# A change to a kernel

A Trainium2 kernel in raw Bass for eight cores. Each change is traced through the code before it is run; then its result is given, and at the end why.

## The inputs

From the reference program:

~~~python
D_MODEL = 1024
BATCH = 8
SEQ = 2048
DEPTH = 1
D_MIX = D_MODEL
FOX_HEADS = 8
FOX_HEAD_DIM = 64
FOX_WIDTH = FOX_HEADS * FOX_HEAD_DIM
MLSTM_HEADS = 4
MLSTM_HEAD_DIM = 128
MLSTM_WIDTH = MLSTM_HEADS * MLSTM_HEAD_DIM
MLSTM_CONV = 4
MLSTM_CHUNK = 64
Q_BLOCK = 128
IN_COLS = 3 * FOX_WIDTH + FOX_HEADS + 3 * MLSTM_WIDTH + 2 * MLSTM_HEADS + MLSTM_WIDTH
D_FF = 2816
FFN_CONV = 3
N_MOD = 6
EPS = 1e-6
def setup_inputs(seed: int = 0) -> dict:
    key = jax.random.key(seed)
    ks = jax.random.split(key, 24)
    f32 = jnp.float32
    nrm = lambda k, shape: jax.random.normal(k, shape, f32)
    x = nrm(ks[0], (BATCH, SEQ, D_MODEL))
    c = nrm(ks[1], (BATCH, D_MODEL))
    w_ada = nrm(ks[2], (DEPTH, D_MODEL, N_MOD * D_MODEL)) * (0.5 * D_MODEL ** -0.5)
    b_ada = 0.02 * nrm(ks[3], (DEPTH, N_MOD * D_MODEL))
    g_pre_mix = 1.0 + 0.05 * nrm(ks[4], (DEPTH, D_MODEL))
    g_post_mix = 1.0 + 0.05 * nrm(ks[5], (DEPTH, D_MODEL))
    w_in = nrm(ks[6], (DEPTH, D_MODEL, IN_COLS)) * D_MODEL ** -0.5
    b_gate = jnp.concatenate([
        3.0 + 0.5 * nrm(ks[7], (DEPTH, FOX_HEADS)),
        0.1 * nrm(ks[8], (DEPTH, MLSTM_HEADS)),
        3.0 + 0.5 * nrm(ks[9], (DEPTH, MLSTM_HEADS))],
        axis=-1)
    mlstm_conv_w = nrm(ks[10], (DEPTH, MLSTM_CONV, 2 * MLSTM_WIDTH)) * MLSTM_CONV ** -0.5
    mlstm_conv_b = 0.02 * nrm(ks[11], (DEPTH, 2 * MLSTM_WIDTH))
    g_mlstm_head = 1.0 + 0.05 * nrm(ks[12], (DEPTH, MLSTM_WIDTH))
    w_out = nrm(ks[13], (DEPTH, D_MIX, D_MODEL)) * D_MIX ** -0.5
    g_pre_ffn = 1.0 + 0.05 * nrm(ks[14], (DEPTH, D_MODEL))
    g_post_ffn = 1.0 + 0.05 * nrm(ks[15], (DEPTH, D_MODEL))
    w_up = nrm(ks[16], (DEPTH, D_MODEL, 2 * D_FF)) * D_MODEL ** -0.5
    ffn_conv_w = nrm(ks[17], (DEPTH, FFN_CONV, 2 * D_FF)) * FFN_CONV ** -0.5
    ffn_conv_b = 0.02 * nrm(ks[18], (DEPTH, 2 * D_FF))
    w_down = nrm(ks[19], (DEPTH, D_FF, D_MODEL)) * D_FF ** -0.5
    return {"x": x, "c": c, "w_ada": w_ada, "b_ada": b_ada, "g_pre_mix": g_pre_mix,
            "g_post_mix": g_post_mix, "w_in": w_in, "b_gate": b_gate, "mlstm_conv_w": mlstm_conv_w,
            "mlstm_conv_b": mlstm_conv_b, "g_mlstm_head": g_mlstm_head, "w_out": w_out,
            "g_pre_ffn": g_pre_ffn, "g_post_ffn": g_post_ffn, "w_up": w_up, "ffn_conv_w": ffn_conv_w,
            "ffn_conv_b": ffn_conv_b, "w_down": w_down}
~~~

## The kernel

This version passes the check below. Parts that the changes do not touch are left out, as marked.

~~~python
import math
from contextlib import ExitStack
import numpy as np
import concourse.bass as bass
import concourse.mybir as mybir
from concourse.bass_utils import run_bass_kernel_spmd
F32 = mybir.dt.float32
BF16 = mybir.dt.bfloat16
AF = mybir.ActivationFunctionType
ALU = mybir.AluOpType
NCORES = 8
SEQ = 2048
DM = 1024
# ... lines 14 to 19 stand in the diff
C_GOM = 64
C_GPF = 72
C_GOF = 80
C_MCW = 88
C_MCB = 120
C_GMH = 128
C_FCW = 132
C_FCB = 264
C_BG = 308
NSM = 324
def build_nc(debug_taps=False):
    nc = bass.Bass("TRN2", target_bir_lowering=False)
    d_xT = nc.dram_tensor("xT", [DM, SEQ], F32, kind="ExternalInput").ap()
    d_x = nc.dram_tensor("x", [SEQ, DM], F32, kind="ExternalInput").ap()
    d_wfm = nc.dram_tensor("wfm", [16 * 128, 1024], F32, kind="ExternalInput").ap()
    d_wtm = nc.dram_tensor("wtm", [128, 8 * 1024], F32, kind="ExternalInput").ap()
    d_gmh = nc.dram_tensor("gmh", [1, 512], F32, kind="ExternalInput")
# ... lines 37 to 41 left out
    d_smalls = nc.dram_tensor("smalls", [128, NSM], F32, kind="ExternalInput").ap()
    d_consts = nc.dram_tensor("consts", [128, 512], F32, kind="ExternalInput").ap()
    d_out = nc.dram_tensor("out", [SEQ, DM], F32, kind="ExternalOutput").ap()
    d_bc = nc.dram_tensor("bcs", [4, 1024], F32)
    d_x1 = nc.dram_tensor("x1s", [SEQ, DM], F32).ap()
    pe, act, dve, pool, sp = nc.tensor, nc.scalar, nc.vector, nc.gpsimd, nc.sync
    def xblk(d, blk):
        return d.rearrange("(c p) t -> p c t", p=128)[:, :, blk * 512:(blk + 1) * 512]
    with ExitStack() as st:
        def sem(name):
            return st.enter_context(nc.semaphore(name))
        def sbt(stack, name, F, dt):
            return stack.enter_context(nc.sbuf_tensor("sb_" + name, [128, F], dt))
        def AP(t, F, off, dims, p0=0, npart=128):
            return bass.AP(t, p0 * F + off, [[F, npart]] + [list(d) for d in dims])
        PSALL = st.enter_context(nc.psum_tensor("ps", [128, 4096], F32))
        PS = [PSALL[:, i * 512:(i + 1) * 512] for i in range(8)]
        smalls = sbt(st, "smalls", NSM, F32)
        cf = sbt(st, "cf", 512, F32)
# ... lines 61 to 64 left out
        modT = sbt(st, "modT", 48, F32)
        der = sbt(st, "der", 32, F32)
        BIGA = sbt(st, "BIGA", 8 * 2048, BF16)
        AR = sbt(st, "AR", 8 * 2048, BF16)
        kcol = sbt(st, "kcol", 4, F32)
        BCE = sbt(st, "BCE", 1024, F32)
        ident_f = cf[:, 0:128]
        tri_f = cf[:, 128:256]
        ones_f = cf[:, 256:384]
# ... lines 74 to 77 left out
        s_const = sem("pool_constants")
        s_small = sem("dma_smalls")
        s_cf = sem("dma_cf")
# ... lines 81 to 83 left out
        s_modps = sem("pe_mod")
        s_mod = sem("dve_mod")
        s_der = sem("dve_der")
        s_der2 = sem("dve_der2")
        stages = [0]
        def end_stage():
            stages[0] += 1
            for e in (pe, act, dve, pool, sp):
# ... lines 92 to 96 left out
        def pool_mod(s):
            j = MODJ[s]
            if s >= 4:
                pool.wait_ge(s_modps, s - 3)
            pool.dma_start(out=WA[s % 4][:], in_=d_wada[j * 128:(j + 1) * 128, :]).then_inc(s_wa[s % 4], 16)
        def pe_mod(s, bank):
            pe.wait_ge(s_wa[s % 4], 16 * (s // 4 + 1))
            if s >= 2:
                pe.wait_ge(s_mod, s - 1)
            for kc in range(8):
                i = pe.matmul(PS[bank][:, 0:1], WA[s % 4][:, kc * 128:(kc + 1) * 128], cs_bf[:, kc:kc + 1],
                              start=(kc == 0), stop=(kc == 7))
            i.then_inc(s_modps, 1)
        def dve_mod(s, bank):
            j = MODJ[s]
            dve.wait_ge(s_modps, s + 1)
            dve.tensor_tensor(modT[:, j:j + 1], PS[bank][:, 0:1],
                              smalls[:, C_BADA + j:C_BADA + j + 1], ALU.add).then_inc(s_mod, 1)
        with ExitStack() as phB:
            OT = sbt(phB, "OT", 8 * 2048, BF16)
            CS = sbt(phB, "CS", 256, F32)
            AI = sbt(phB, "AI", 64, F32)
            FW = sbt(phB, "FW", 12416, BF16)
            OTF = OT[:].bitcast(F32)
            XB = [OTF[:, i * 4096:(i + 1) * 4096] for i in range(2)]
            WTM = FW[:, 0:8192]
            WM = [FW[:, 8192 + i * 1024: 8192 + (i + 1) * 1024] for i in range(4)]
# ... lines 124 to 129 stand in the diff
                ch = 8 + n % 8
                pool.dma_start(out=WM[n % 4], in_=d_wfm[ch * 128:(ch + 1) * 128, :]).then_inc(s_wm[n % 4], 16)
            with ExitStack() as ph:
                WA = [sbt(ph, f"wa{i}", 1024, BF16) for i in range(4)]
                GT = sbt(ph, "GT", 256, F32)
                GX = sbt(ph, "GX", 256, F32)
                SPc = sbt(ph, "SPc", 256, F32)
                OFFS = sbt(ph, "OFFS", 17 * 16, F32)
                MID = sbt(ph, "MID", 128, F32)
                BIASF = sbt(ph, "BIASF", 1024, F32)
                QK = sbt(ph, "QKf", 4 * 2048, BF16)
                QZ = AR
                VA = sbt(ph, "VA", 16 * 1024, BF16)
                s_xb = [sem(f"dma_xb{i}") for i in range(2)]
                s_sq = sem("act_sqA")
                s_ssum = sem("pe_ssumA")
                s_ln = sem("act_lnA")
                s_rstd = sem("act_rstdA")
                s_xn = sem("dve_xnA")
# ... lines 149 to 155 stand in the diff
                s_k = sem("dve_k")
                s_vps = sem("pe_v")
                s_va = sem("act_va")
                s_vd = sem("dve_va")
                s_gps = sem("pe_gates")
                s_g = sem("dve_gate_steps")
                s_ga = sem("act_gate_steps")
                s_gcum = sem("pe_gate_sums")
                s_s = sem("pe_scores")
                s_exp = sem("act_p")
                s_o = sem("pe_o")
                s_rd = sem("dve_recip")
                s_on = sem("dve_o")
                LA = 3
# ... lines 170 to 176 stand in the diff
                    WTV = FW[:, 8192:12416]
# ... lines 178 to 183 stand in the diff
                    pool.memset(kcol[:, 2:3], 1.0).then_inc(s_const, 1)
                    for s in range(4):
                        pool_mod(s)
                    pool.memset(onesD[:], 2.0 ** -10).then_inc(s_const, 1)
# ... lines 188 to 218 stand in the diff
                        i = pe.matmul(PS[4 + blk % 2], onesD[:, :], SQ[:, kc * 512:(kc + 1) * 512],
                                      start=(kc == 0), stop=(kc == 7))
                    i.then_inc(s_ssum, 1)
                def pe_bank(n):
                    if n >= 4:
                        blk, s = (n - 4) // 12, (n - 4) % 12
                        if s >= 8:
                            pe.wait_ge(s_vd, 4 * blk + s - 7)
                        elif s % 2 == 0:
                            pe.wait_ge(s_k, 4 * blk + s // 2 + 1)
                        else:
                            pe.wait_ge(s_qz, 2 * (4 * blk + s // 2 + 1))
                    return PS[n % 4]
                def pe_proj(blk, s):
                    bank = pe_bank(12 * blk + s)
                    if s < 8:
                        ch = s // 2 + (4 if s % 2 == 0 else 0)
                        if blk == 0:
                            pe.wait_ge(s_w[ch], 16)
# ... lines 238 to 243 left out
                    else:
                        tt = blk * 4 + s - 8
                        if tt == 0:
                            pe.wait_ge(s_wtv, 16)
                        for kc in range(8):
                            i = pe.matmul(bank, BIGA[:, kc * 2048 + tt * 128: kc * 2048 + (tt + 1) * 128],
                                          WTV[:, kc * 528: kc * 528 + 512], start=(kc == 0), stop=(kc == 7))
                        i.then_inc(s_vps, 1)
                def pe_gates(blk):
                    if blk == 0:
                        pe.wait_ge(s_mod, 16)
                    for tt in range(blk * 4, blk * 4 + 4):
                        for kc in range(8):
                            i = pe.matmul(PS[6][:, tt * 16:(tt + 1) * 16],
                                          BIGA[:, kc * 2048 + tt * 128: kc * 2048 + (tt + 1) * 128],
                                          WTV[:, kc * 528 + 512: kc * 528 + 528], start=(kc == 0), stop=(kc == 7))
                    i.then_inc(s_gps, 1)
                def pe_f():
# ... lines 262 to 268 stand in the diff
                        if blk == 3:
                            pe.wait_ge(s_h, 8 * (blk + 1))
                            pe_gates(3)
                        for s in range(12):
                            pe_proj(blk, s)
                            if blk < 3 and s == 2:
                                pe_ssum(blk + 1)
                            if blk == 3 and s == 2:
                                pe.wait_ge(s_cf, 16)
                                pe.wait_ge(s_ga, 2)
                                pe.wait_ge(s_g, 1)
                                pe.matmul(PS[6][:, 0:256], tri_f, SPc[:, 0:256], start=True, stop=True)
                                pe.matmul(PS[7][:, 0:256], ones_f, SPc[:, 0:256], start=True, stop=True).then_inc(s_gcum, 1)
                        if blk < 3:
                            pe_gates(blk)
                    pe.wait_ge(s_k, 16)
# ... lines 285 to 288 left out
                    for idx in range(len(items) + LA):
                        if idx < len(items):
                            h, qb, j = items[idx]
# ... lines 292 to 295 left out
                            if idx >= 4:
                                pe.wait_ge(s_exp, idx - 3)
                            i = pe.matmul(PS[idx % 4][:, 0:nq],
                                          QK[:, (h // 2) * 2048 + j * 128: (h // 2) * 2048 + (j + 1) * 128],
                                          QZ[:, h * 2048 + q0: h * 2048 + q0 + nq], start=True, stop=(not diag))
                            if diag:
                                i = pe.matmul(PS[idx % 4][:, 0:128], ident_b, trineg_b, start=False, stop=True)
                            i.then_inc(s_s, 1)
                        if idx >= LA:
                            ib = idx - LA
                            h, qb, j = items[ib]
                            last = (j == 2 * qb + 1)
                            nq = 128 if last else 256
                            oc0 = 128 if last else 0
                            pe.wait_ge(s_exp, ib + 1)
                            if j == 0 and h * 8 + qb >= 2:
                                pe.wait_ge(s_on, h * 8 + qb - 1)
                            i = pe.matmul(PS[4 + (qb % 2)][:, oc0:oc0 + nq],
                                          VA[:, (j * 8 + h) * 128:(j * 8 + h + 1) * 128], PT[ib % 4][:, 0:nq],
                                          start=(j == 0), stop=last)
# ... lines 316 to 324 stand in the diff
                        act.wait_ge(s_ssum, blk)
                    act.activation(SQ[:, 0:4096], XB[blk % 2], AF.Square).then_inc(s_sq, 1)
                def act_rstd(blk):
                    act.wait_ge(s_ssum, blk + 1)
                    if blk:
                        act.wait_ge(s_xn, 8 * blk)
                    act.activation(RSTD[:, 0:512], PS[4 + blk % 2], AF.Ln, bias=kcol[:, 0:1]).then_inc(s_ln, 1)
                    act.wait_ge(s_ln, blk + 1)
                    act.activation(RSTD[:, 0:512], RSTD[:, 0:512], AF.Exp, scale=-0.5).then_inc(s_rstd, 1)
                def act_q(blk, ch):
                    bank = PS[(12 * blk + 2 * ch + 1) % 4]
                    act.wait_ge(s_qps, 4 * blk + ch + 1)
                    for hh in range(2):
                        hq = 2 * ch + hh
                        act.activation(QZ[hh * 64:(hh + 1) * 64, hq * 2048 + blk * 512: hq * 2048 + (blk + 1) * 512],
                                       bank[hh * 64:(hh + 1) * 64, :], AF.Identity, scale=0.125).then_inc(s_qz, 1)
                def act_f():
                    act.wait_ge(s_small, 16)
                    act.activation(cs_bf[:], smalls[:, C_C:C_C + 8], AF.Silu).then_inc(s_cs, 1)
# ... lines 344 to 350 stand in the diff
                        else:
                            act.wait_ge(s_g, 2)
                            act.activation(SPc[:, 0:256], GX[:, 0:256], AF.Exp, scale=-1.0).then_inc(s_ga, 1)
                            act.wait_ge(s_ga, 1)
                            act.activation(SPc[:, 0:256], SPc[:, 0:256], AF.Ln, bias=kcol[:, 2:3]).then_inc(s_ga, 1)
                        act_q(blk, 0)
                        if blk < 3:
                            act_rstd(blk + 1)
                        for ch in range(1, 4):
                            act_q(blk, ch)
                        for tt in range(blk * 4, blk * 4 + 4):
                            act.wait_ge(s_vps, tt + 1)
                            act.activation(AP(VA, 16384, tt * 1024, [[256, 4], [1, 64]]),
                                           AP(PSALL, 4096, (tt % 4) * 512, [[128, 4], [1, 64]]), AF.Copy).then_inc(s_va, 1)
                    act.wait_ge(s_g, G_END)
                    for idx in range(len(items)):
                        h, qb, j = items[idx]
                        nq = 128 if j == 2 * qb + 1 else 256
                        bcol = j * 64 + qb * 8 + h
                        act.wait_ge(s_s, idx + 1)
                        act.activation(PT[idx % 4][:, 0:nq], PS[idx % 4][:, 0:nq], AF.Exp,
                                       bias=BIASF[:, bcol:bcol + 1]).then_inc(s_exp, 1)
                def dve_xn(blk, c):
                    dve.wait_ge(s_rstd, blk + 1)
                    xs = XB[blk % 2][:, c * 512:(c + 1) * 512]
                    dve.tensor_tensor(xs, xs, RSTD[:, 0:512], ALU.mult).then_inc(s_xn, 1)
                def dve_h(blk, c):
                    dve.wait_ge(s_xn, blk * 8 + c + 1)
                    dve.tensor_scalar(hblk(c, blk), XB[blk % 2][:, c * 512:(c + 1) * 512], der[:, c:c + 1], modT[:, c:c + 1],
                                      ALU.mult, ALU.add).then_inc(s_h, 1)
                def dve_norm(blk, c):
                    if c < 8:
                        dve_xn(blk, c)
# ... lines 384 to 389 left out
                def dve_vcopy(tt):
                    dve.wait_ge(s_va, tt + 1)
                    dve.tensor_copy(AP(VA, 16384, tt * 1024 + 128 + 64, [[256, 4], [1, 64]]),
                                    AP(PSALL, 4096, (tt % 4) * 512 + 64, [[128, 4], [1, 64]])).then_inc(s_vd, 1)
                def dve_gates1():
# ... lines 395 to 397 left out
                    dve.tensor_tensor(AP(GX, 256, 0, [[16, 16], [1, 16]]), AP(GT, 256, 0, [[16, 16], [1, 16]]),
                                      AP(smalls, NSM, C_BG, [[0, 16], [1, 16]]), ALU.add).then_inc(s_g, 1)
                    dve.memset(OFFS[:, 0:16], 0.0).then_inc(s_g, 1)
                def dve_gates2():
                    dve.wait_ge(s_gcum, 1)
                    for j in range(16):
                        dve.wait_ge(s_g, 3 + j)
                        dve.tensor_tensor(OFFS[:, (j + 1) * 16:(j + 2) * 16], PS[7][:, j * 16:(j + 1) * 16],
                                          OFFS[:, j * 16:(j + 1) * 16], ALU.add).then_inc(s_g, 1)
                    dve.wait_ge(s_g, 19)
                    dve.tensor_tensor(AP(MID, 128, 0, [[16, 8], [1, 16]]), AP(OFFS, 272, 0, [[32, 8], [1, 16]]),
                                      AP(OFFS, 272, 32, [[32, 8], [1, 16]]), ALU.add).then_inc(s_g, 1)
                    dve.tensor_tensor(CS[:, 0:256], PS[6][:, 0:256], OFFS[:, 0:256], ALU.add).then_inc(s_g, 1)
                    dve.wait_ge(s_g, 20)
                    dve.tensor_scalar(MID[:, 0:128], MID[:, 0:128], 0.5, None, ALU.mult).then_inc(s_g, 1)
                def dve_gates3():
                    dve.wait_ge(s_g, 22)
                    for j in range(16):
                        dve.tensor_tensor(AP(BIASF, 1024, j * 64, [[8, 8], [1, 8]]),
                                          AP(CS, 256, j * 16, [[0, 8], [1, 8]]),
                                          AP(MID, 128, 0, [[16, 8], [1, 8]]), ALU.subtract).then_inc(s_g, 1)
# ... lines 419 to 439 stand in the diff
                        dve_h(0, c)
                    for blk in range(4):
                        if blk == 3:
                            dve_gates1()
                        dve_kcopy(blk, 0)
                        dve_kcopy(blk, 1)
                        if blk < 3:
                            dve_norm(blk + 1, 0)
                            dve_norm(blk + 1, 1)
                            dve_kcopy(blk, 2)
                            dve_norm(blk + 1, 2)
                            dve_norm(blk + 1, 3)
                            dve_kcopy(blk, 3)
                            for u in range(4):
                                dve_norm(blk + 1, 4 + u)
                                dve_vcopy(blk * 4 + u)
# ... lines 456 to 458 left out
                            dve_kcopy(blk, 2)
                            dve_kcopy(blk, 3)
                            dve_gates3()
                            for u in range(4):
                                dve_vcopy(blk * 4 + u)
                            dve_gates4()
                    for idx in range(len(items) + LA):
                        if idx >= LA:
                            h, qb, j = items[idx - LA]
                            c, p0, rd, bn = h // 2, (h % 2) * 64, qb % 2, h * 8 + qb
                            if j == 2 * qb + 1:
                                dve.wait_ge(s_o, bn + 1)
                                dve.reciprocal(RD[rd][p0:p0 + 64, 0:256],
                                               PS[4 + rd][64 - p0:128 - p0, 0:256]).then_inc(s_rd, 1)
                                dve.wait_ge(s_rd, bn + 1)
                                dve.tensor_tensor(OT[p0:p0 + 64, c * 2048 + qb * 256: c * 2048 + (qb + 1) * 256],
# ... lines 475 to 486 stand in the diff
                act_f()
                dve_f()
                end_stage()
            WOR = sbt(phB, "WOR", 8192, BF16)
            WO = WOR
# ... lines 492 to 498 stand in the diff
                ACM = [WORF[:, i * 1024:(i + 1) * 1024] for i in range(3)]
                SIG = [WORF[:, 3072 + i * 512: 3584 + i * 512] for i in range(2)]
                TAILS = sbt(ph, "tails", 8 * 3, F32)
                GMB = sbt(ph, "gmb", 512, F32)
                GP = sbt(ph, "GP", 8 * 512, BF16)
                V = [sbt(ph, f"Vm{i}", 516, BF16) for i in range(3)]
                WK = [sbt(ph, f"WK{i}", 512, F32) for i in range(2)]
                P = [sbt(ph, f"Pm{i}", 512, BF16) for i in range(2)]
                KT = [sbt(ph, f"KT{i}", 512, BF16) for i in range(2)]
                VW = [sbt(ph, f"VW{i}", 516, BF16) for i in range(2)]
                SQ4 = [sbt(ph, f"SQ4_{i}", 516, F32) for i in range(2)]
                Y = [sbt(ph, f"Ym{i}", 512, BF16) for i in range(2)]
                CT = sbt(ph, "CT", 516, F32)
                CD = sbt(ph, "CDm", 516, F32)
                CB = [sbt(ph, f"CBm{i}", 516, BF16) for i in range(2)]
                A0 = sbt(ph, "A0", 129, F32)
                RWP = [sbt(ph, f"RWP{i}", 100, F32) for i in range(2)]
# ... lines 516 to 558 left out
                def bc4(t, F, c, inner):
                    return AP(t, F, c, [[1, 4], [0, inner]])
                def h129(ap):
                    return ap.rearrange("p (h l) -> p h l", h=4)
                def num_ap(off, n):
                    return AP(PSALL, 4096, 4 * 512 + off, [[512, 2], [129, 2], [1, n]])
# ... lines 565 to 570 left out
                def pool_m():
# ... lines 572 to 576 left out
                    for i in range(3):
                        pool.memset(AP(V[i], 516, 128, [[129, 4], [1, 1]]), 1.0).then_inc(s_cinit, 1)
                    for half in range(2):
                        for i in range(8):
# ... lines 581 to 587 left out
                            pool.tensor_scalar(sg, sg, 0.5, 0.5, ALU.mult, ALU.add).then_inc(s_sg, 1)
# ... lines 589 to 591 left out
                            pool.tensor_tensor(GP[:, i * 512:(i + 1) * 512], sg, GMB[:], ALU.mult).then_inc(s_gp, 1)
# ... lines 593 to 601 left out
                        for c in range(half * 8, half * 8 + 8):
                            if c == 0:
                                pool_wk(0)
                            if c < 15:
                                pool_wk(c + 1)
                                if c:
                                    pool.wait_ge(s_ct, c)
                                    pool.wait_ge(s_cb2, c)
                                pool.tensor_tensor(h129(CD[:]), h129(CT[:]), bc4(GE, 256, DECAY + (c + 1) * 4, 129),
                                                   ALU.mult).then_inc(s_cd, 1)
                                pool.wait_ge(s_mv, c + 1)
                                if c >= 2:
                                    pool.wait_ge(s_dl, c - 1)
                                pool.tensor_tensor(h129(VW[c % 2][:]), h129(V[c % 3][:]), bc4(GE, 256, WGN + c * 4, 129),
                                                   ALU.mult).then_inc(s_vw, 1)
                def pool_wk(c):
                    if c >= 2:
                        pool.wait_ge(s_p, c - 1)
                    pool.tensor_tensor(h4(WK[c % 2][:]), AP(cf, 512, 128, [[0, 4], [1, 128]]), bc4(GE, 256, WG + c * 4, 128),
# ... lines 621 to 630 stand in the diff
                    half, p = n // 8, n % 2
                    pe.wait_ge(s_wm[n % 4], 16 * (n // 4 + 1))
                    if n >= 2:
                        pe.wait_ge(s_mtap, tapcum(n - 1))
                    if n == 8:
                        pe.wait_ge(s_mv, 8)
                        pe.wait_ge(s_p, 8)
                    if n == 9:
                        pe.wait_ge(s_kt, 8)
                        pe.wait_ge(s_ot, 8)
                    for b2 in range(2):
                        for kc in range(8):
                            i = pe.matmul(PS[2 * p + b2], WM[n % 4][:, kc * 128:(kc + 1) * 128], hblk(kc, 2 * half + b2),
                                          start=(kc == 0), stop=(kc == 7))
                    i.then_inc(s_mps, 1)
                def pe_o(t):
                    if t >= 2:
# ... lines 648 to 671 left out
                def pe_m():
                    for half in range(2):
                        c0 = half * 8
                        for i8 in range(8):
                            pe_qk(c0 + i8)
                            if half == 1 and i8 == 0:
                                pe_yt(7)
                            if half == 0 or i8 >= 1:
                                pe_o(c0 + i8 - (1 if half else 0))
# ... lines 681 to 695 left out
                        pe_v(c0)
                        for c in range(c0, c0 + 8):
# ... lines 698 to 711 left out
                            if c + 1 < c0 + 8:
# ... lines 713 to 738 left out
                            if c > c0:
                                pe_yt(c - 1)
                    pe_yt(15)
                def act_conv(n):
                    p, ch = n % 2, n % 8
                    act.wait_ge(s_mps, n + 1)
# ... lines 745 to 748 left out
                    act.activation(ACM[n % 3], PSALL[:, 1024 * p: 1024 * (p + 1)], AF.Identity,
                                   bias=smalls[:, C_MCB + ch: C_MCB + ch + 1],
                                   scale=smalls[:, C_MCW + ch * 4 + 3: C_MCW + ch * 4 + 4]).then_inc(s_macc, 1)
# ... lines 752 to 761 left out
                def act_v(c):
# ... lines 763 to 765 left out
                    act.activation(AP(V[c % 3], 516, 0, [[129, 4], [1, 128]]), h4(PS[0]), AF.Copy).then_inc(s_mv, 1)
# ... lines 767 to 779 left out
                def act_ot(c):
                    act.wait_ge(s_ytp, c + 1)
                    act.activation(AP(OT, 16384, 4 * 2048 + c * 128, [[2048, 4], [1, 128]]),
                                   h4(PS[3].bitcast(BF16)[:, 0:512]), AF.Copy).then_inc(s_ot, 1)
                def act_m():
                    for half in range(2):
                        c0 = half * 8
                        for i8 in range(8):
                            act_conv(c0 + i8)
                            if half == 1 and i8 == 0:
                                act_ot(7)
                            if half == 0 or i8 >= 1:
                                act_tanh(c0 + i8 - (1 if half else 0))
                            if i8:
                                act_silu(c0 + i8 - 1)
                        if half == 1:
                            act_tanh(15)
                        act_silu(c0 + 7)
# ... lines 798 to 803 left out
                        act_v(c0)
                        for c in range(c0, c0 + 8):
                            if c > c0:
# ... lines 807 to 811 left out
                            if c > c0:
                                act_r(c - 1)
                            if c + 1 < c0 + 8:
                                act_v(c + 1)
                            if c >= c0 + 2:
                                act_ot(c - 2)
                            act_sq(c)
                        if half == 0:
                            act_cb(c0 + 7)
                        act_r(c0 + 7)
                        act_ot(c0 + 6)
                    act_ot(15)
                def dve_taps(n):
# ... lines 825 to 827 left out
                    for k in range(1, 4):
                        wcol = smalls[:, C_MCW + ch * 4 + 3 - k: C_MCW + ch * 4 + 4 - k]
                        if k > 1:
                            dve.wait_ge(s_mtap, tapcum(n) + (k - 1) * (2 if half else 1))
                        dve.scalar_tensor_tensor(acc[:, k:1024], PSALL[:, base: base + 1024 - k], wcol, acc[:, k:1024],
                                                 ALU.mult, ALU.add).then_inc(s_mtap, 1)
                        if half:
                            dve.scalar_tensor_tensor(acc[:, 0:k], TAILS[:, ch * 3 + 3 - k: ch * 3 + 3], wcol, acc[:, 0:k],
                                                     ALU.mult, ALU.add).then_inc(s_mtap, 1)
# ... lines 837 to 841 left out
                def dve_g_b():
# ... lines 843 to 845 left out
                    for k in range(4):
                        src, dst, sh = RWP[k % 2], RWP[(k + 1) % 2], 4 * 2 ** k
                        dve.wait_ge(s_gcd, 3 + k)
                        dve.tensor_tensor(dst[0:1, 36:100], src[0:1, 36:100], src[0:1, 36 - sh:100 - sh],
                                          ALU.max).then_inc(s_gcd, 1)
                def dve_g_c():
# ... lines 852 to 856 left out
                    dve.tensor_tensor(GARG[:, 128:192].rearrange("p (c h) -> p c h", h=4),
                                      AP(CS, 256, 12, [[16, 16], [1, 4]]), AP(MB, 68, 4, [[4, 16], [1, 4]]),
# ... lines 859 to 862 left out
                def dve_norm_m(c):
# ... lines 864 to 866 left out
                    dve.tensor_reduce(SSQ[:, c4], sq[:, :, 0:128], mybir.AxisListType.X, ALU.add).then_inc(s_ssq, 1)
                    dve.scalar_tensor_tensor(E2[:, c4], AP(SQ4[c % 2], 516, 128, [[129, 4]]), 128.0 * EPS,
                                             GE[:, FLOOR + c * 4: FLOOR + c * 4 + 4], ALU.mult, ALU.max).then_inc(s_e2, 1)
                    dve.wait_ge(s_ssq, c + 1)
                    dve.wait_ge(s_e2, c + 1)
                    dve.tensor_tensor(RR[:, c4], SSQ[:, c4], E2[:, c4], ALU.add).then_inc(s_tt, 1)
                def dve_state(c):
                    dve.wait_ge(s_dl, c + 1)
                    dve.wait_ge(s_cd, c + 1)
                    dve.tensor_tensor(CT[:].rearrange("p (b l) -> p b l", b=2), CD[:].rearrange("p (b l) -> p b l", b=2),
                                      AP(PSALL, 4096, 6 * 512, [[512, 2], [1, 258]]), ALU.add).then_inc(s_ct, 1)
                def dve_y(c):
# ... lines 879 to 882 left out
                    for h in range(4):
                        dve.scalar_tensor_tensor(Y[c % 2][:, h * 128:(h + 1) * 128], hcol(4, h)[:, 0:128],
                                                 RR[:, c * 4 + h: c * 4 + h + 1],
                                                 GP[:, (c % 8) * 512 + h * 128: (c % 8) * 512 + (h + 1) * 128],
                                                 ALU.mult, ALU.mult).then_inc(s_ym, 1)
                def dve_m():
                    for half in range(2):
                        c0 = half * 8
                        for i8 in range(8):
                            dve_taps(c0 + i8)
# ... lines 893 to 899 left out
                        for c in range(c0, c0 + 8):
                            if c > c0:
# ... lines 902 to 904 left out
                            dve.tensor_tensor(P[c % 2][:], PS[1], WK[c % 2][:], ALU.mult).then_inc(s_p, 1)
                            if c > c0:
                                dve_y(c - 1)
                            dve_norm_m(c)
                        if half == 0:
                            dve_state(c0 + 7)
                        dve_y(c0 + 7)
# ... lines 912 to 929 left out
            with ExitStack() as ph:
# ... lines 931 to 954 left out
                def pool_c():
# ... lines 956 to 958 left out
                    for t in range(0, 16, 2):
# ... lines 960 to 962 left out
                        pool.tensor_tensor(HB[t % 3][:], H0[t % 2][:], BC[2][:], ALU.add).then_inc(s_hbp, 1)
                def sp_c():
                    for t in range(16):
                        if t >= 4:
                            sp.wait_ge(s_x1, t - 3)
                        sp.dma_start(out=XT[t % 4][:], in_=tile_rows(d_x, t)).then_inc(s_xt[t % 4], 16)
                        if t >= 4:
                            sp.dma_start(out=tile_rows(d_x1, t - 4), in_=X1[(t - 4) % 3][:]).then_inc(s_xs[(t - 4) % 3], 16)
                    for t in range(12, 16):
                        sp.wait_ge(s_x1, t + 1)
                        sp.dma_start(out=tile_rows(d_x1, t), in_=X1[t % 3][:]).then_inc(s_xs[t % 3], 16)
                    sp.wait_ge(s_xs[0], 16 * 6)
                    sp.wait_ge(s_xs[1], 16 * 5)
                    sp.wait_ge(s_xs[2], 16 * 5)
# ... lines 977 to 1002 left out
                def act_c():
                    for t in range(16 + 3):
# ... lines 1005 to 1020 left out
                        if t >= 3:
                            act.wait_ge(s_tp, t - 2)
                            act.activation(AP(BIGA, 16384, (t - 3) * 128, [[2048, 8], [1, 128]]),
                                           PS[6 + (t - 3) % 2].bitcast(BF16), AF.Copy).then_inc(s_ht, 1)
                def dve_c():
                    for t in range(16 + 1):
                        if t < 16:
# ... lines 1028 to 1032 left out
                            dve.scalar_tensor_tensor(X1[t % 3][:], PSALL[:, 1024 * (t % 3): 1024 * (t % 3 + 1)],
                                                     SS[:, 32 + t: 33 + t], BC[0][:], ALU.mult, ALU.mult).then_inc(s_xm, 1)
                            dve.wait_ge(s_xm, t + 1)
                            dve.wait_ge(s_xt[t % 4], 16 * (t // 4 + 1))
                            dve.tensor_tensor(X1[t % 3][:], X1[t % 3][:], XT[t % 4][:], ALU.add).then_inc(s_x1, 1)
                        if t >= 1:
# ... lines 1039 to 1042 left out
                            dve.scalar_tensor_tensor(H0[u % 2][:], X1[u % 3][:], SS[:, 48 + u: 49 + u], BC[1][:], ALU.mult,
                                                     ALU.mult).then_inc(s_h0, 1)
                            if u % 2 == 1:
# ... lines 1046 to 1048 left out
                                dve.tensor_tensor(HB[u % 3][:], H0[u % 2][:], BC[2][:], ALU.add).then_inc(s_hbd, 1)
# ... lines 1050 to 1054 left out
        with ExitStack() as ph:
# ... lines 1056 to 1058 left out
            with ExitStack() as ph2:
# ... lines 1060 to 1063 left out
                def pool_u():
# ... lines 1065 to 1070 left out
                    for i in range(22):
# ... lines 1072 to 1080 left out
                        pool.tensor_tensor(G[:, i * 2048:(i + 1) * 2048], ACC[(2 * i) % 3][:, 0:2048],
                                           ACC[(2 * i + 1) % 3][:, 0:2048], ALU.mult).then_inc(s_gg, 1)
# ... lines 1083 to 1095 left out
                def act_acc(w, hf):
# ... lines 1097 to 1100 left out
                    act.activation(ACC[w % 3][:, hf * 1024:(hf + 1) * 1024], PSALL[:, o + hf * 1024: o + (hf + 1) * 1024],
                                   AF.Identity, bias=smalls[:, C_FCB + ch: C_FCB + ch + 1],
                                   scale=smalls[:, C_FCW + ch * 3 + 2: C_FCW + ch * 3 + 3]).then_inc(s_acc, 1)
# ... lines 1104 to 1112 left out
                def dve_u():
                    for w in range(44):
                        ch, o = up_chunk(w), 2048 * (w % 2)
                        for hf in range(2):
                            dve.wait_ge(s_acc, 2 * w + hf + 1)
                            for tap in (1, 0):
# ... lines 1119 to 1122 left out
                                dve.scalar_tensor_tensor(
                                    ACC[w % 3][:, lo:hi], PSALL[:, o + lo - sh: o + hi - sh],
                                    smalls[:, C_FCW + ch * 3 + tap: C_FCW + ch * 3 + tap + 1], ACC[w % 3][:, lo:hi],
                                    ALU.mult, ALU.add).then_inc(s_tap, 1)
# ... lines 1127 to 1130 left out
            with ExitStack() as ph2:
# ... lines 1132 to 1144 left out
                def sp_store(t):
                    sp.wait_ge(s_xo, t + 1)
                    sp.dma_start(out=d_out[t * 128:(t + 1) * 128, :], in_=Y[t % 2]).then_inc(s_out[t % 2], 16)
                def sp_e():
                    sp.wait_ge(s_ups, 4 * 44)
                    for t in range(16):
                        if t >= 3:
                            sp_store(t - 3)
                        sp.dma_start(out=XT[t % 3], in_=d_x1[t * 128:(t + 1) * 128, :]).then_inc(s_xl[t % 3], 16)
                    for t in range(13, 16):
                        sp_store(t)
                    sp.wait_ge(s_out[0], 16 * 8)
                    sp.wait_ge(s_out[1], 16 * 8)
# ... lines 1158 to 1188 left out
                def dve_e():
                    for t in range(16):
# ... lines 1191 to 1193 left out
                        dve.scalar_tensor_tensor(Y[t % 2], PSALL[:, 1024 * (t % 4): 1024 * (t % 4 + 1)],
                                                 SS[:, 16 + t: 17 + t], BCE[:], ALU.mult, ALU.mult).then_inc(s_y, 1)
                        dve.wait_ge(s_y, t + 1)
                        dve.wait_ge(s_xl[t % 3], 16 * (t // 3 + 1))
                        dve.tensor_tensor(Y[t % 2], Y[t % 2], XT[t % 3], ALU.add).then_inc(s_xo, 1)
# ... lines 1199 to 1211 left out
def _prep(inputs):
# ... lines 1213 to 1228 left out
    sm[:, C_GOM:C_GOM + 8] = _vec(f("g_post_mix")[0])
    sm[:, C_GPF:C_GPF + 8] = _vec(f("g_pre_ffn")[0])
    sm[:, C_GOF:C_GOF + 8] = _vec(f("g_post_ffn")[0])
# ... lines 1232 to 1249 left out
    for b in range(NCORES):
        smb = sm.copy()
        smb[:, C_C:C_C + 8] = _vec(c[b])
        in_maps.append({"xT": np.ascontiguousarray(x[b].T), "x": np.ascontiguousarray(x[b]), "wfm": wfm, "wtm": wtm, "gmh": gmh, "wtv": wtv, "wout": wout,
                        "wup": wup, "wdown": wdown, "wada": wada, "smalls": smb, "consts": consts})
# ... lines 1255 to 1263 left out
~~~

## The check

Each version is built for the chip and then run in the instruction-level simulator with its race detector on. The run must end, and the outputs must be finite and agree with the reference within bounds. A version can fail by a data race, a semaphore race, a deadlock, NaN or inf, wrong values, a read of memory that it has not written, or a refusal by the build. The simulator fills memory that was never written with NaN and refuses most reads of bytes that still belong to an earlier tile.

## Change 1, to the kernel above

~~~diff
--- before.py
+++ after.py
@@ -14,6 +14,7 @@
 DFF = 2816
 EPS = 1e-6
 NEG = -30000.0
+BF16_ONE_PAIR = 1.0 + 0x3F80 / 2.0 ** 23
 C_C = 0
 C_BADA = 8
 C_GPM = 56
@@ -124,6 +125,7 @@
             s_wtm = sem("dma_wtm")
             s_wm = [sem(f"dma_wm{i}") for i in range(4)]
             s_mps = sem("pe_mproj")
+            s_bcw = sem("dma_bc_out")
             def pool_wm(n):
                 if n >= 4:
                     pool.wait_ge(s_mps, n - 3)
@@ -149,7 +151,7 @@
                 s_h = sem("dve_hA")
                 s_wtv = sem("dma_wtv")
                 s_w = [sem(f"dma_wq{i}") for i in range(8)]
-                s_zero = sem("dve_qz_va_init")
+                s_zero = sem("pool_qz_va_init")
                 s_qps = sem("pe_q")
                 s_kps = sem("pe_k")
                 s_qz = sem("act_qz")
@@ -170,7 +172,7 @@
                 items = [(h, qb, j) for h in range(8) for qb in range(8) for j in range(2 * qb + 2)]
                 G_CS, G_END = 21, 39
                 def mod_due(idx):
-                    return idx % 17 == 5 and idx // 17 < 32
+                    return idx % 9 == 4 and idx // 9 < 32
                 with ExitStack() as phW:
                     SQ = sbt(phW, "sqA", 4096, BF16)
                     RSTD = BCE
@@ -178,6 +180,11 @@
                     W = [FW[:, i * 1024:(i + 1) * 1024] for i in range(8)]
                 PT = [sbt(ph, f"ptf{i}", 256, BF16) for i in range(4)]
                 RD = [sbt(ph, f"rdf{i}", 256, F32) for i in range(2)]
+                VAF = VA[:].bitcast(F32).rearrange("p (n l) -> p n l", l=128)
+                def pool_zero(hq):
+                    pool.memset(QZ[:, hq * 2048:(hq + 1) * 2048].bitcast(F32), 0.0).then_inc(s_zero, 1)
+                def pool_ones(i):
+                    pool.memset(VAF[:, i * 16:(i + 1) * 16, 32:96], BF16_ONE_PAIR).then_inc(s_zero, 1)
                 def pool_f():
                     pool.memset(kcol[:, 0:1], EPS).then_inc(s_const, 1)
                     pool.memset(kcol[:, 1:2], -0.5 * math.log(128.0)).then_inc(s_const, 1)
@@ -188,31 +195,42 @@
                     pool.memset(onesH[:], 2.0 ** -7).then_inc(s_const, 1)
                     for s in range(4, 16):
                         pool_mod(s)
+                        if s < 12:
+                            pool_zero(s - 4)
                     for n, ch in enumerate((4, 0, 5, 1, 6, 2, 7, 3)):
-                        if n == 2:
-                            pool.wait_ge(s_xb[1], 16)
                         pool.dma_start(out=W[ch], in_=d_wfm[ch * 128:(ch + 1) * 128, :]).then_inc(s_w[ch], 16)
                     pool.dma_start(out=WTV, in_=d_wtv).then_inc(s_wtv, 16)
                     pool.dma_start(out=cb[:], in_=d_consts).then_inc(s_cb, 16)
+                    for i in range(4):
+                        pool_ones(i)
+                    pool.wait_ge(s_vps, 4)
+                    for s in range(16, 20):
+                        pool_mod(s)
                     pool.wait_ge(s_qps, 16)
                     pool.wait_ge(s_kps, 16)
                     pool.wait_ge(s_vps, 16)
                     pool.wait_ge(s_gps, 4)
                     for n in range(4):
                         pool_wm(n)
+                    for s in range(20, 28):
+                        pool_mod(s)
                     pool.dma_start(out=WTM, in_=d_wtm).then_inc(s_wtm, 16)
-                    for s in range(16, 48):
+                    for s in range(28, 48):
                         pool_mod(s)
                 def sp_f():
                     sp.dma_start(out=smalls[:], in_=d_smalls).then_inc(s_small, 16)
                     for blk in range(4):
                         if blk == 1:
-                            sp.dma_start(out=cf[:], in_=d_consts).then_inc(s_cf, 16)
-                            sp.wait_ge(s_modps, 12)
+                            sp.wait_ge(s_w[6], 16)
                         if blk >= 2:
                             sp.wait_ge(s_h, 8 * (blk - 1))
                         sp.dma_start(out=XB[blk % 2].rearrange("p (c t) -> p c t", c=8),
                                      in_=xblk(d_xT, blk)).then_inc(s_xb[blk % 2], 16)
+                    sp.dma_start(out=cf[:], in_=d_consts).then_inc(s_cf, 16)
+                    sp.wait_ge(s_der2, 3)
+                    for v, (src, c0) in enumerate([(der, 8), (der, 16), (modT, 24), (der, 24)]):
+                        sp.dma_start(out=bass.AP(d_bc, v * 1024, [[1, 128], [128, 8]]), in_=src[:, c0:c0 + 8],
+                                     allow_slow_non_contiguous=True).then_inc(s_bcw, 16)
                 def pe_ssum(blk):
                     pe.wait_ge(s_sq, blk + 1)
                     for kc in range(8):
@@ -262,7 +280,7 @@
                     pe.wait_ge(s_cs, 1)
                     for s in range(16):
                         pe_mod(s, 6 + (s % 2))
-                        if s == 9:
+                        if s == 7:
                             pe.wait_ge(s_const, 5)
                             pe_ssum(0)
                     for blk in range(4):
@@ -316,9 +334,9 @@
                             if last:
                                 i.then_inc(s_o, 1)
                         if mod_due(idx):
-                            if idx // 17 == 0:
+                            if idx // 9 == 0:
                                 pe.wait_ge(s_g, G_CS)
-                            pe_mod(16 + idx // 17, 6 + ((idx // 17) % 2))
+                            pe_mod(16 + idx // 9, 6 + ((idx // 9) % 2))
                 def act_square(blk):
                     act.wait_ge(s_xb[blk % 2], 16 * (blk // 2 + 1))
                     if blk:
@@ -344,7 +362,7 @@
                     act.wait_ge(s_const, 5)
                     act_square(0)
                     act_rstd(0)
-                    act.wait_ge(s_zero, 16)
+                    act.wait_ge(s_zero, 12)
                     for blk in range(4):
                         if blk < 3:
                             act_square(blk + 1)
@@ -419,21 +437,23 @@
                 def dve_gates4():
                     dve.tensor_tensor(AP(AI, 64, 0, [[4, 16], [1, 4]]), AP(CS, 256, 12, [[16, 16], [1, 4]]),
                                       AP(GX, 256, 8, [[16, 16], [1, 4]]), ALU.add).then_inc(s_g, 1)
+                def dve_der2():
+                    dve.wait_ge(s_mod, 48)
+                    dve.tensor_tensor(der[:, 8:16], modT[:, 16:24], smalls[:, C_GOM:C_GOM + 8], ALU.mult).then_inc(s_der2, 1)
+                    dve.scalar_tensor_tensor(der[:, 16:24], modT[:, 32:40], 1.0, smalls[:, C_GPF:C_GPF + 8],
+                                             ALU.add, ALU.mult).then_inc(s_der2, 1)
+                    dve.tensor_tensor(der[:, 24:32], modT[:, 40:48], smalls[:, C_GOF:C_GOF + 8], ALU.mult).then_inc(s_der2, 1)
                 def dve_f():
                     dve.wait_ge(s_small, 16)
                     for s in range(16):
                         dve_mod(s, 6 + (s % 2))
-                        if s < 8:
-                            dve.memset(QZ[:, s * 2048:(s + 1) * 2048].bitcast(F32), 0.0).then_inc(s_zero, 1)
-                        else:
-                            dve.memset(VA[:, (s - 8) * 2048:(s - 7) * 2048], 1.0).then_inc(s_zero, 1)
                         if s == 8:
                             dve.wait_ge(s_mod, 8)
                             dve.scalar_tensor_tensor(der[:, 0:8], modT[:, 8:16], 1.0, smalls[:, C_GPM:C_GPM + 8],
                                                      ALU.add, ALU.mult).then_inc(s_der, 1)
-                        if s >= 12:
-                            dve_xn(0, 2 * s - 24)
-                            dve_xn(0, 2 * s - 23)
+                        if s >= 11 and s < 15:
+                            dve_xn(0, 2 * s - 22)
+                            dve_xn(0, 2 * s - 21)
                     dve.wait_ge(s_der, 1)
                     dve.wait_ge(s_mod, 16)
                     for c in range(8):
@@ -475,12 +495,9 @@
                                                   PS[4 + rd][p0:p0 + 64, 0:256], RD[rd][p0:p0 + 64, 0:256],
                                                   ALU.mult).then_inc(s_on, 1)
                         if mod_due(idx):
-                            dve_mod(16 + idx // 17, 6 + ((idx // 17) % 2))
-                    dve.wait_ge(s_mod, 48)
-                    dve.tensor_tensor(der[:, 8:16], modT[:, 16:24], smalls[:, C_GOM:C_GOM + 8], ALU.mult).then_inc(s_der2, 1)
-                    dve.scalar_tensor_tensor(der[:, 16:24], modT[:, 32:40], 1.0, smalls[:, C_GPF:C_GPF + 8],
-                                             ALU.add, ALU.mult).then_inc(s_der2, 1)
-                    dve.tensor_tensor(der[:, 24:32], modT[:, 40:48], smalls[:, C_GOF:C_GOF + 8], ALU.mult).then_inc(s_der2, 1)
+                            dve_mod(16 + idx // 9, 6 + ((idx // 9) % 2))
+                            if idx // 9 == 31:
+                                dve_der2()
                 pool_f()
                 sp_f()
                 pe_f()
@@ -492,7 +509,6 @@
             WORF = WOR[:].bitcast(F32)
             s_wo = [sem(f"dma_wo{m}") for m in range(8)]
             BC = [sbt(phB, f"BC{v}", 1024, F32) for v in range(3)] + [BCE]
-            s_bcw = sem("dma_bc_out")
             s_bc = sem("dma_bc_in")
             with ExitStack() as ph:
                 QKm = AR
@@ -621,10 +637,8 @@
                                        ALU.mult).then_inc(s_wk, 1)
                 def sp_m():
                     sp.dma_start(out=GMB[:], in_=bass.AP(d_gmh, 0, [[0, 128], [1, 512]])).then_inc(s_gmb, 16)
-                    for v, (src, c0) in enumerate([(der, 8), (der, 16), (modT, 24), (der, 24)]):
-                        sp.dma_start(out=bass.AP(d_bc, v * 1024, [[1, 128], [128, 8]]), in_=src[:, c0:c0 + 8],
-                                     allow_slow_non_contiguous=True).then_inc(s_bcw, 16)
                     sp.wait_ge(s_bcw, 64)
+                    sp.wait_ge(s_mps, 4)
                     for v in range(4):
                         sp.dma_start(out=BC[v][:], in_=bass.AP(d_bc, v * 1024, [[0, 128], [1, 1024]])).then_inc(s_bc, 16)
                 def pe_qk(n):
~~~

### Trace

1. Hunks in order.
 - New constant `BF16_ONE_PAIR`.
 - `s_bcw` is declared earlier, still on the outer stack; its later declaration is removed.
 - `s_zero` changes writer from DVE to Pool.
 - `mod_due` goes from period 17 to period 9.
 - New `VAF`, `pool_zero` and `pool_ones` write QZ (AR) and VA.
 - `pool_f`: memsets added, the `s_xb[1]` wait dropped, `pool_mod(16..27)` moved earlier, WTM moved later.
 - `sp_f`: block 1 waits on `s_w[6]`, the cf load goes last, and der/modT stores to `d_bc` are added.
 - `pe_f`: `pe_ssum(0)` moves to s==7. `act_f` waits `s_zero` 12.
 - `dve_f`: memsets removed, `dve_xn` one trip earlier, `dve_der2` inside the attention loop.
 - `sp_m`: stores removed, a wait on `s_mps` 4 added.

2. Is the packed constant 1.0 in both halves? 0x3F80/2^23 added to 1.0 puts 0x3F80 in the low mantissa bits, giving fp32 bits 0x3F803F80. The sum is exact in fp32. Each bf16 half is 0x3F80, which is 1.0. The destination is SBUF, which GpSimd may write.

3. Does the smaller ones region cover what PE reads from VA? VA is 16384 bf16, or 8192 fp32, or 64 groups of 128 fp32. `VAF[:, i*16:(i+1)*16, 32:96]` for i = 0..3 covers all 64 groups at bf16 columns 64..191 of each 256. ACT writes `tt*1024, [[256,4],[1,64]]`, columns 0..63. DVE writes from `128 + 64`, columns 192..255. Token tile 0 owns groups 0..3 and tile 15 owns 60..63. 64+128+64 = 256, so no column stays unwritten and none is written twice.

4. QZ zeroing: `if s < 12: pool_zero(s - 4)` with s = 4..11 gives hq 0..7, each 2048 bf16, so 16384 in all. `s_zero` reaches 8 + 4 = 12, matching `act.wait_ge(s_zero, 12)`. ACT writes QZ only after that wait and then raises `s_qz`, which PE waits on in `pe_bank`. The zero halves and the ones are thus ordered before PE through ACT. One writer and one threshold leave no ambiguous count.

5. Could ACT's wait on 12 close a cycle? `pool_ones` follows `pool_mod(4..15)` (waits on `s_modps` 1..12), then W, WTV and cb issues without waits. PE reaches `s_modps` 12 after `pe_ssum(0)` at s==7. That needs `s_sq` 1 and five `s_const`: three kcol, onesD, onesH, all issued before `pool_mod(4)`. ACT's `act_square(0)` and `act_rstd(0)` precede the `s_zero` wait. XB[0] is loaded by SP with no wait. No edge runs back.

6. DVE reordering: trips s = 11..14 call `dve_xn(0, 0..7)`, eight in all. At s = 11 DVE blocks on `s_rstd` 1, after `dve_mod(11)`. PE at s = 12 needs `s_mod` 11, already posted, and `pe_ssum(0)` came at s = 7, so `s_rstd` arrives without DVE. `act_square` read XB[0] before `s_rstd`, so the in-place multiply is ordered. PS[4], read by the Ln, is not one of the mod banks 6 and 7.

7. SP loads: block 1 waits `s_w[6]` 16, the fifth W issue. Dropping Pool's `s_xb[1]` wait removes what would otherwise have been a cycle here. W lies in FW and XB in OT, so neither wait protected bytes. Block 2 waits `s_h` 8 and block 3 waits 16, from DVE work on blocks 0 and 1.

8. cf is now issued after the block 3 load. The printed reads in this stage are `tri_f` and `ones_f`, after `pe.wait_ge(s_cf, 16)` in block 3. SP issues cf once `s_h` is 16, which DVE reaches during block 0's pass, so PE is not stranded. Omitted lines that read cf cannot be checked.

9. Pool weights: `pool_mod(16..19)` waits `s_modps` 13..16, meaning PE finished s = 12..15 in the same WA slots. The prior wait `s_vps` 4 comes from block 0 of PE, whose W and WTV were already issued. After `s_qps`, `s_kps`, `s_vps` 16 and `s_gps` 4, `pool_wm(0..3)` overwrites WTV's range. WTM overwrites W's range later still, so all readers are done. `pool_mod(20)` needs `s_modps` 17, given by `pe_mod(16)` at idx 4, whose weights were loaded before. pe_mod(27) waits `s_wa[3]` 16*7, raised by the seventh load of that slot. Counts agree.

10. Attention: items number 8*72 = 576. Due trips are idx = 4, 13, ..., 283, which is 32 trips for s = 16..47. At idx 4 PE waits `s_g` 21. Counting DVE steps, gates1 must give 3 for the printed `3 + j` waits; sixteen OFFS steps give 19, MID 20, CS 21. Both readers of banks 6 and 7 have finished then. s = 17 at idx 13 uses bank 7, also past that wait. For s = 18 the wait `s_mod` 17 means DVE read bank 6 for s = 16.

11. Can PE and DVE block each other at the denser period? DVE at idx 9k+4 needs PE's `pe_mod` at that same idx. PE before it needs `s_on` bn-1 when j is 0: the head/query block two earlier, whose last item is below PE's ib, so DVE normalised it at an earlier idx. PE's `s_mod` need is two mods back. Inside ACT's loop the exponentials wait on `s_s` only. For k = 31, idx 283, both loops run past it; no cycle forms.

12. `dve_der2` runs at idx 283 after `dve_mod(47)` and waits `s_mod` 48. That wait is what a same-engine read-after-write needs: the Trainium skill's VectorE page says the DRAIN alone does not make it safe. der[:, 8:32] has no printed competing reader.

13. Do the early stores read finished data? `sp.wait_ge(s_der2, 3)` covers all three DVE writes, and modT 24:32 is covered through DVE's own `s_mod` 48 wait. `s_bcw` gets four increments of 16. `sp.wait_ge(s_bcw, 64)` in `sp_m` is the full sum, so partial completions cannot satisfy it; the Trainium skill's DMA page says only full counts mean landed data. DRAM is read only afterwards. The semaphore lives in phB, surviving the stage, as `s_wm` does across the same `end_stage`, whose body is omitted.

14. `sp.wait_ge(s_mps, 4)` follows the GMB issue. `pe_qk(0..3)` depends on WM weights, hblk and taps, not BC. `pool_wm(0..3)` was issued earlier, so `s_mps` reaches 4. WTM being later is covered by `s_wtm`, whose consumer line is omitted.

15. Weighing: the riskiest new access is Pool's partial ones fill of VA read by PE. It is closed by the 64..191 coverage and `act.wait_ge(s_zero, 12)`. The next is the early `d_bc` store, closed by `s_der2` 3 and `s_bcw` 64. No fault was found; omitted lines leave slight doubt. A pass is forecast.

Verdict before the run: it passes the check (chance of passing: 88 in 100).

### Result

The version passed the check.

## Why change 1 passed

A near version failed with a data race:

~~~text
RaceCondition: Serialization hazard (Pool instruction with Q7 core 4 writing SBUF partitions 64-79 then Pool instruction with Q7 core 0 writing SBUF partitions 64-79): the earlier instruction is Pool instruction #13 and engine Pool is only synchronized with Pool instructions through #4 when the current instruction issues; two Q7 cores both reading, or both writing, the same 16 SBUF partitions at the same time can corrupt data and hang the Pool engine (seen on trn2 hardware). Make the Pool engine wait for the earlier instruction's completion before it issues the current one.
Earlier instruction:
[cut]
~~~

From that version to this one:

~~~diff
--- before.py
+++ after.py
@@ -183,6 +183,5 @@
                 VAF = VA[:].bitcast(F32).rearrange("p (n l) -> p n l", l=128)
                 def pool_zero(hq):
-                    p0 = 64 - (hq % 2) * 64
-                    pool.memset(QZ[p0:p0 + 64, hq * 2048:(hq + 1) * 2048].bitcast(F32), 0.0).then_inc(s_zero, 1)
+                    pool.memset(QZ[:, hq * 2048:(hq + 1) * 2048].bitcast(F32), 0.0).then_inc(s_zero, 1)
                 def pool_ones(i):
                     pool.memset(VAF[:, i * 16:(i + 1) * 16, 32:96], BF16_ONE_PAIR).then_inc(s_zero, 1)
~~~

The easiest break was the move of the zero fill to Pool. `pool_zero` now writes `QZ[:, hq * 2048:(hq + 1) * 2048]`, with all 128 partitions starting at 0. The printed Pool memsets around it (`kcol`, `onesD`, `onesH`, the `VAF` fills) also take every partition. Each Q7 core therefore writes the same 16 partitions in every one of them.

The near version used `p0 = 64 - (hq % 2) * 64`, so an even `hq` started at partition 64. Cores are counted from the operand's start, so core 0 wrote partitions 64-79. In a full-width memset those partitions belong to core 4. The message reports that order: core 4, then core 0, with Pool synchronized only through #4 while the earlier instruction is #13.

The message does not name the tiles. The earlier one is likely the `onesH` memset, since it is full width and comes just before `pool_mod(4)` and `pool_zero(0)`. The hazard concerns partitions, so disjoint bytes do not help.

The rule is in the message, and the Trainium skill's GPSIMD page adds that consecutive Pool instructions are no barrier between cores. Before the change these fills were `dve.memset`, so Pool was not involved. The passing version was not run on a chip.

The trace in hindsight. The forecast was right, but no step asked which Q7 core writes which partitions, the risk the near version exposed. Steps 3 and 4 settled coverage and the count of 12, not the order between Pool instructions. Step 15 named the ones fill as riskiest and closed it by columns and `s_zero`, which would not have stopped the near version's fault.

One aside was wrong: step 13 says the semaphore "lives in phB", but `sem` enters every semaphore on `st`, the outer stack, as step 1 had it; its conclusion that `s_bcw` survives the stage holds. Step 8's "which DVE reaches during block 0's pass" rests on the left-out part of `dve_norm`; step 10's "gates1 must give 3" was inferred with lines of `dve_gates1` left out. The pass settles the doubts about the `s_w[6]` wait, the later `cf` load and the earlier `d_bc` stores in the simulator.

To carry over. When fills move to Pool with no wait on the earlier one's completion and no explicit drain between them (the `s_modps` wait in `pool_mod` is not one), check that Pool operands writing some of the same 16-partition groups start at the same partition, since there a different start hands the same 16 partitions to another Q7 core even when the bytes are disjoint.
